# A change to a kernel

A Trainium2 kernel in raw Bass. Each change is traced through the code before it is run; then its result is given, and at the end why.

## The inputs

From the reference program:

~~~python
D_MODEL = 1024
BATCH = 1
SEQ = 1024
DEPTH = 1
N_MEM = 256
DN_HEADS = 4
DN_HEAD_DIM = 128
DN_CONV = 4
DN_CHUNK = 64
SA_HEADS = 4
SA_HEAD_DIM = 64
SA_KV_RANK = 128
IDX_HEADS = 8
IDX_DIM = 64
IDX_TOPK_MAX = 256
QBLOCK = 128
MEM_HEADS = 4
MEM_HEAD_DIM = 64
DN_WIDTH = DN_HEADS * DN_HEAD_DIM
SA_WIDTH = SA_HEADS * SA_HEAD_DIM
MEM_WIDTH = MEM_HEADS * MEM_HEAD_DIM
MIX_WIDTH = DN_WIDTH + SA_WIDTH + MEM_WIDTH
IN_SPLITS = (
    DN_WIDTH, DN_WIDTH, DN_WIDTH, DN_WIDTH, DN_HEADS, DN_HEADS,
    SA_WIDTH, SA_KV_RANK, SA_WIDTH, IDX_HEADS * IDX_DIM, IDX_DIM, IDX_HEADS,
    MEM_WIDTH, MEM_WIDTH,
)
IN_WIDTH = sum(IN_SPLITS)
DEEPNORM_ALPHA = (2.0 * DEPTH) ** 0.25
DEEPNORM_BETA = (8.0 * DEPTH) ** -0.25
LN_EPS = 1e-5
RMS_EPS = 1e-6
kernel_name = 'hybrid_deltanet_dsa_memory_deepnorm'
_drawn_inputs = setup_inputs
def setup_inputs(seed: int = 0) -> dict:
    key = jax.random.key(seed)
    ks = jax.random.split(key, 14)
    nrm = jax.random.normal
    x = nrm(ks[0], (BATCH, SEQ, D_MODEL), jnp.float32)
    mem = nrm(ks[1], (BATCH, N_MEM, D_MODEL), jnp.float32)
    w_in = nrm(ks[2], (DEPTH, D_MODEL, IN_WIDTH), jnp.float32) * D_MODEL ** -0.5
    v0 = 2 * DN_WIDTH
    w_in = w_in.at[:, :, v0:v0 + DN_WIDTH].multiply(DEEPNORM_BETA)
    conv_w = nrm(ks[3], (DEPTH, DN_CONV, 3 * DN_WIDTH), jnp.float32) * DN_CONV ** -0.5
    dn_a_log = jnp.log(jax.random.uniform(ks[4], (DEPTH, DN_HEADS), jnp.float32, 1.0, 16.0))
    dt = jnp.exp(jax.random.uniform(ks[5], (DEPTH, DN_HEADS), jnp.float32,
                                    float(np.log(1e-3)), float(np.log(1e-1))))
    dn_dt_bias = dt + jnp.log(-jnp.expm1(-dt))
    dn_norm_w = 1.0 + 0.02 * nrm(ks[6], (DEPTH, DN_HEAD_DIM), jnp.float32)
    kv_norm_w = 1.0 + 0.02 * nrm(ks[7], (DEPTH, SA_KV_RANK), jnp.float32)
    w_uk = nrm(ks[8], (DEPTH, SA_HEADS, SA_KV_RANK, SA_HEAD_DIM), jnp.float32) * SA_KV_RANK ** -0.5
    w_uv = nrm(ks[9], (DEPTH, SA_HEADS, SA_KV_RANK, SA_HEAD_DIM), jnp.float32) * (SA_KV_RANK ** -0.5 * DEEPNORM_BETA)
    w_mem_kv = nrm(ks[10], (DEPTH, D_MODEL, 2 * MEM_WIDTH), jnp.float32) * D_MODEL ** -0.5
    w_mem_kv = w_mem_kv.at[:, :, MEM_WIDTH:].multiply(DEEPNORM_BETA)
    w_out = nrm(ks[11], (DEPTH, MIX_WIDTH, D_MODEL), jnp.float32) * (MIX_WIDTH ** -0.5 * DEEPNORM_BETA)
    ln_g = 1.0 + 0.02 * nrm(ks[12], (DEPTH, D_MODEL), jnp.float32)
    ln_b = 0.02 * nrm(ks[13], (DEPTH, D_MODEL), jnp.float32)
    return {'x': x, 'mem': mem, 'w_in': w_in, 'conv_w': conv_w, 'dn_a_log': dn_a_log,
            'dn_dt_bias': dn_dt_bias, 'dn_norm_w': dn_norm_w, 'kv_norm_w': kv_norm_w,
            'w_uk': w_uk, 'w_uv': w_uv, 'w_mem_kv': w_mem_kv, 'w_out': w_out,
            'ln_g': ln_g, 'ln_b': ln_b}
def setup_inputs(seed=0):
    import zlib
    import numpy as np
    out = dict(_drawn_inputs(seed))
    spreads = {}
    factors = {'mem': 6.608,
     'dn_a_log': 2.915,
     'dn_norm_w': 59.472,
     'kv_norm_w': 26.665,
     'w_uk': 2.796,
     'w_mem_kv': 5.886,
     'ln_g': 8.359,
     'ln_b': 7.939}
    for name, (base, spread) in spreads.items():
        noise = np.random.default_rng([zlib.crc32(name.encode()), seed]).standard_normal(out[name].shape)
        drawn = base * np.exp(spread * noise) if base else spread * noise
        out[name] = __import__('jax').numpy.asarray(drawn.astype(out[name].dtype))
    for name, factor in factors.items():
        out[name] = (out[name] * factor).astype(out[name].dtype)
    return out
~~~

## The kernel

This version passes the check below. Parts that the changes do not touch are left out, as marked.

~~~python
from contextlib import ExitStack
import numpy as np
import concourse.bass as bass
from concourse import mybir
P = 128
SEQ, DM = 1024, 1024
NB = SEQ // P
KT = DM // P
NMEM = 256
DNH, DND = 4, 128
SAH, SAD, RANK = 4, 64, 128
IXH, IXD = 8, 64
TOPK = 256
DNW = DNH * DND
OFF, acc_ = {}, 0
for name_, width_ in (("qa", DNW), ("ka", DNW), ("va", DNW), ("za", DNW), ("ba", DNH), ("aa", DNH), ("qs", 256),
                      ("ckv", RANK), ("zs", 256), ("qi", IXH * IXD), ("ki", IXD), ("wi", IXH), ("qm", 256), ("zm", 256)):
    OFF[name_] = acc_
    acc_ += width_
ALPHA = 2.0 ** 0.25
LN_EPS, RMS_EPS = 1e-5, 1e-6
SLOPES = [2.0 ** (-8.0 * (i + 1) / SAH) for i in range(SAH)]
BIG = 1.0e30
TINY = 2.0 ** -126
N_SEL = NB - 2
FLOAT_BITS = 32
COUNT_GROUPS = ((7, 2), (6, 3), (5, 4))
NLEV = 7
BASE = 16
LEV0 = 4
N_MASKS = NLEV - LEV0
DIAG = P // BASE
LANES = NB * DIAG
DIAG_ROW = BASE * P + BASE
N_SIDE = 12
STAGED_MEM = ("kmT", "vm")
N_SLOTS = 3
BLOCK_ORDER = (3, 4, 2, 5, 1, 6, 0, 7)
SELECT_ORDER = (3, 4, 2, 5, 6, 7)
PLACE = {b: n for n, b in enumerate(BLOCK_ORDER)}
XS_W = SAH * (SEQ + P)
MIXT_AT = 10240
Q_HI_AT, Q_FIRST_AT, QM_FIRST_AT = 6656, 512, 1024
F32 = mybir.dt.float32
F32R = mybir.dt.float32r
BF16 = mybir.dt.bfloat16
U32 = mybir.dt.uint32
ALU = mybir.AluOpType
ACT = mybir.ActivationFunctionType
AX = mybir.AxisListType.X
C_ID, C_TRI, C_NEG, C_CAUS, C_ONE, C_LEV, C_KT = 0, 128, 256, 384, 512, 640, 640 + (NLEV - LEV0) * 128
C_BIT = C_KT + SEQ
C_ALL = C_BIT + 32
def shape_constants():
    c = np.zeros((P, C_ALL), np.float32)
    p, f = np.arange(P)[:, None], np.arange(P)[None, :]
    c[:, C_ID:C_ID + P] = p == f
    c[:, C_TRI:C_TRI + P] = p <= f
    c[:, C_NEG:C_NEG + P] = np.where(p <= f, 0.0, -BIG)
    c[:, C_CAUS:C_CAUS + P] = np.where(f <= p, 0.0, -BIG)
    c[:, C_ONE:C_ONE + P] = 1.0
    for i in range(LEV0, NLEV):
        s = 1 << i
        at = C_LEV + (i - LEV0) * P
        c[:, at:at + P] = (p // (2 * s) == f // (2 * s)) & (p % (2 * s) < s) & (f % (2 * s) >= s)
    c[:, C_KT:C_BIT] = np.arange(SEQ)[None, :] - p - (SEQ - P)
    c[:, C_BIT:] = (1 << np.arange(32, dtype=np.uint32)).view(np.float32)
    return c
def idx_chunks(b):
    w = (b + 1) * P
    return [(0, w)] if w <= 512 else [(0, w // 2), (w // 2, w)]
def score_at(b):
    return sum((i + 1) * P for i in range(2, b))
SCORE_W = score_at(NB)
N_SIDE_AHEAD = 16
N_LAST_FILLED = 5
LOW_BEHIND = 4
SELECT_RATE = 0.90
QUIET = ("fill", 1.5, 0)
MASK_KEYS = 1350
def make_plan():
    plan = []
    add = plan.append
    selection = [[("count", 0, NB - 1)]]
    selection += [[("count", it, b) for b in group] for it in range(1, FLOAT_BITS) for group in COUNT_GROUPS]
    selection += [[("reach", b)] for b in range(NB - 1, 2, -1)] + [[("reach", 2), ("threshold",)]]
    selection += [[("dm", b, i)] for b in SELECT_ORDER for i in range(6)]
    due = []
    def update():
        while due:
            add(due.pop(0))
    def select(n=1):
        done = 0
        while selection and done < n and not due:
            group = selection.pop(0)
            for e in group:
                add(e)
            if group[-1][0] == "count" and group[-1][2] == (COUNT_GROUPS[-1][-1] if group[-1][1] else NB - 1):
                due.append(("update", group[-1][1]))
            done += 1
        return done
    add(("split", "ki"))
    for i in range(KT):
        add(("x", 0, i))
    add(("split", "qi0"))
    add(("kiT", 0))
    add(("split", "qi1"))
    add(("qiT", 0, 0))
    for i in range(KT):
        add(("x", 1, i))
    add(("qiT", 1, 0))
    add(("kiT", 1))
    add(("split", "qi2"))
    add(("qiT", 0, 1))
    add(("split", "qi3"))
    add(("qiT", 1, 1))
    add(("qiT", 2, 0))
    add(("split", "ckv"))
    add(("qiT", 2, 1))
    add(("qiT", 3, 0))
    add(("split", "k0"))
    add(("qiT", 3, 1))
    add(("ckvT", 0))
    add(("smallT",))
    add(("wis",))
    add(("ckvT", 1))
    add(("cTok", 0))
    add(("cTok", 1))
    def part_of(h, part, second=(), fourth=()):
        units = [[("proj", h, part, t, s)] for t in range(2) for s in range(4)]
        units[1] = [*second, *units[1]]
        units[3] = [*fourth, *units[3]]
        if part < 2:
            units[3].append(("conv", h, part, 0, 0))
            units[4].append(("conv", h, part, 0, 1))
            units[7].append(("conv", h, part, 1, 0))
        if part == 0:
            units[0].append(("conv", h, 1, 1, 1))
        return units
    def value_part(h, rest):
        taps = [("tap", h, t, j) for t in range(2) for j in range(4)]
        return [*part_of(h, 2), *[[*u, tap] for u, tap in zip(rest, taps)], [("silu", h, 2)], *rest[len(taps):]]
    def head(h, rest):
        return [*part_of(h, 1), *part_of(h, 0, [("silu", h, 1)]), [("conv", h, 0, 1, 1), ("silu", h, 0)], *value_part(h, rest)]
    side = [[("side", g, t, s)] for g in range(N_SIDE) for t in range(2) for s in range(4)]
    add(("gate_inputs",))
    keys, queries = part_of(0, 1), part_of(0, 0, [("silu", 0, 1)])
    for i in range(4):
        keys[2 * i + 1].append(("latent_squares", i))
    queries[0].append(("gate_values",))
    queries[3] += [("tok", 0, a, 1) for a in range(2)]
    queries[6].append(("ksum", 0))
    first_work = [*keys, [("kmT",)], [("gates",)], *queries, [("conv", 0, 0, 1, 1), ("gate_sums",)], [("vm",)], [("silu", 0, 0)], []]
    n_units = len(first_work)
    index_tiles = [("idx", b, j, c) for b in range(2, NB) for c in range(len(idx_chunks(b))) for j in range(IXH)]
    for i, e in enumerate(index_tiles):
        add(e)
        if e[1] > 2 and e[2:] == (4, 0):
            add(("count", 0, e[1] - 1))
        if (n_units - len(first_work)) * len(index_tiles) < n_units * (i + 1):
            for u in first_work.pop(0):
                add(u)
    for unit in first_work:
        for u in unit:
            add(u)
    add(("gate_exps",))
    add(("knorm", 0))
    owed, silus = [0.0, 0], [0]
    first_block = BLOCK_ORDER[0]
    def mask_cost(e):
        return (e[1] + 1) * P * (2 if e[0] == "dm" and e[2] == 2 else 1)
    def masks(keys):
        owed[1] = min(owed[1] + keys, 2 * SEQ)
        while selection and not due and owed[1] >= mask_cost(selection[0][0]):
            owed[1] -= mask_cost(selection[0][0])
            select()
    def woven(steps, todo, rate=SELECT_RATE):
        steps = [s if isinstance(s, tuple) else ("fill", s, rate) for s in steps]
        whole, at, n_units = sum(s[1] for s in steps if s[0] == "fill"), 0, len(todo)
        for s in steps:
            if s[0] != "fill":
                add(s)
                continue
            at += s[1]
            owed[0] += s[2] or 0
            if s[2] is not None:
                update()
            while todo and n_units - len(todo) < n_units * at / whole:
                for e in todo.pop(0):
                    add(e)
                    silus[0] += e[0] == "silu"
            if selection and selection[0][0][0] != "count":
                if s[2]:
                    masks(int(MASK_KEYS * s[1]))
            elif silus[0] == 0 and s[2]:
                owed[0] -= select(int(owed[0] >= 1))
            silus[0] = 0
        assert not todo
    def scores(b, h):
        return [("sc", b, h, c) for c in range(len(idx_chunks(b)))]
    def pair(kind, h, *rest):
        return [(kind, h, a, *rest) for a in range(2)]
    def keys_in(h):
        return [*pair("tok", h, 1), ("ksum", h)]
    def keys_scaled(h):
        return [*pair("GB", h), ("KB", h, 0)], [("KB", h, 1)]
    def product(h):
        return [*pair("U", h), ("diag_out", h)]
    ahead = [*pair("GB", 0), 1, ("KB", 0, 0), ("KB", 0, 1), 1, 1, 1, *pair("KBT", 0), 1, 1, 1, *product(0), *[1] * 4, ("latent_scale",), ("base", 0), *[1] * 5, ("diag_back", 0), 2]
    woven(ahead, value_part(0, side[:N_SIDE_AHEAD]))
    side = side[N_SIDE_AHEAD:]
    for h in range(DNH):
        more = h + 1 < DNH
        after = h + 1
        steps = [*pair("At", h), *pair("tok", h, 0), ("diag_load", h)]
        steps += [1, 1, *pair("tok", h, 2), 1] if more else [("fill", 1, None)] * 2 + [*pair("tok", h, 2), ("fill", 1, None)]
        steps += [("fill", 1, 0)]
        for s in range(LEV0, NLEV):
            if not more and s == LEV0 + 2:
                steps += [("values", 0), ("values", 1)]
            steps += [*pair("M", h, s), *([("fill", 0, SELECT_RATE)] if s == LEV0 else []), 1.5, QUIET if s == NLEV - 1 and more else 1.5]
            if not more and s < NLEV - 1:
                steps += [("cT", s - LEV0)]
            if not more and s == NLEV - 1:
                steps += [("kh", 0, 0)]
            if s == NLEV - 1 and more:
                steps += [("knorm", after)]
            steps += pair("XY", h, s)
            if s == NLEV - 1 and more:
                steps += [*keys_scaled(after)[0], QUIET, *keys_scaled(after)[1], *pair("nw", h), QUIET]
            elif s == NLEV - 1:
                steps += [1.5, *pair("nw", h), 1.5]
            else:
                steps += [1.5, 1.5]
            if s == NLEV - 2 and more:
                steps += keys_in(after)
        steps += [1]
        for b in range(NB):
            if more:
                steps += {1: pair("KBT", after), 2: product(after), 4: [("base", after)], 6: [("diag_back", after)]}.get(b, [])
            if more or b < N_LAST_FILLED:
                if not more:
                    steps += [[("values", 3), ("q_first",), ("kh", 0, 1)], [], [("kh", 1, 0)], [("kh", 1, 1)], [("values", 2), ("qsplit", first_block), ("qsplit", BLOCK_ORDER[1])]][b]
                steps += [("scanV", h, b), 1.2, ("scanS", h, b), 1]
            else:
                n = b - N_LAST_FILLED
                steps += [("scanV", h, b), *scores(first_block, n), ("scanS", h, b), *(scores(first_block, 3) if b == NB - 1 else [])]
        if more:
            work, side = head(after, side[:16]), side[16:]
        else:
            work, side = side, []
        woven(steps, work, SELECT_RATE if more else 1.0)
    def attention(b):
        units = [[("mpT", b, 0)], [("mpT", b, 1)], *[[("pT", b, k)] for k in range(b + 1)]]
        units[min(3, b + 2)].append(("rinv", b))
        units += [[] for _ in range(max(0, 5 - len(units)))]
        for j in range(b // 2):
            units[min(2 * j + 5, len(units) - 1)].append(("weighted", b, j))
        return units
    def half_out(b, i):
        s0 = 2 * i
        pieces = [[("y", b, c, s0 + s)] for c in range(2) for s in range(2)]
        if i:
            return [[("mixT", b, i), ("mix_split", b, i)], [], [], [], [], *pieces]
        return [[("mixT", b, i)], [("mix_split", b, i)], [], [], *pieces]
    def merged(*queues):
        placed = sorted(((i + off) / (len(q) + off), qi, i) for qi, (off, q) in enumerate(queues) for i in range(len(q)))
        return [queues[qi][1][i] for _, qi, i in placed]
    update()
    while selection:
        select()
        update()
    last = BLOCK_ORDER[-1]
    for n, b in enumerate(BLOCK_ORDER):
        prev, nb = BLOCK_ORDER[n - 1] if n else None, BLOCK_ORDER[n + 1] if n + 1 < NB else None
        queues, held = [(0, attention(b))], []
        if n == 0:
            queues[0][1][2:2] = [[("msc", b, 0), ("msc", b, 1)], []]
            queues[0][1][0:2] = []
            queues[0][1][5:5] = [[("mpT", b, 0)], [("mpT", b, 1)]]
            queues[0][1][2].append(("finals",))
        if nb is not None:
            at = [scores(nb, h) for h in range(SAH)]
            at[1] = [*at[1], *([("qsplit", BLOCK_ORDER[n + 2])] if n + 2 < NB else [])]
            place = 2 if n else 4
            at[place:place] = [[("msc", nb, 0), ("msc", nb, 1)]]
            queues.append((0.5, at))
        if n == 1:
            before = half_out(prev, 0)
            after = half_out(prev, 1)
            out = [*before[:2], after[0], [], *[[("y", prev, c, s)] for c in range(2) for s in range(4)]]
        elif n:
            out = half_out(prev, 1)
        else:
            out = [[("split", f"out{i}")] for i in range(2)]
        if n:
            out[-1].append(("rstd", prev))
            mine = half_out(b, 0)
            if n == 1:
                for i, at_unit in enumerate((0, 0, 1, 2, 4, 5)):
                    out[at_unit].append(("split", f"out{i + 2}"))
                out[1].append(("deltanet_scale", b))
            else:
                add(("deltanet_scale", b))
            mine[2].append(("ln", prev))
            held = mine[-2:]
            queues.append((1, [*out, *mine[:-2]]))
        else:
            queues.append((4, out))
        for unit in merged(*queues):
            for e in unit:
                add(e)
        for unit in held[:1]:
            for e in unit:
                add(e)
        add(("norms", b))
        add(("memory", b))
        add(("weighted", b, b // 2))
        if n == 0:
            add(("deltanet_scale", b))
        for unit in held[1:]:
            for e in unit:
                add(e)
    for e in [*sum(half_out(last, 1), []), ("rstd", last), ("ln", last)]:
        add(e)
    assert plan.index(("scanS", DNH - 2, NB - 1)) < plan.index(("reach", 7))
    assert plan.index(("At", DNH - 1, 1)) < plan.index(("dm", SELECT_ORDER[0], 1))
    assert plan.index(("tok", DNH - 1, 1, 2)) < plan.index(("dm", SELECT_ORDER[0], 2))
    assert all(plan.index(("At", h - 1, 1)) < plan.index(("conv", h, 1, 0, 0)) for h in range(1, DNH))
    assert all(plan.index(("silu", h, 1)) < plan.index(("tok", h, 0, 1)) for h in range(DNH))
    return with_splits(plan)
def group_of(e):
    k = e[0]
    if k == "qiT":
        return f"qi{e[1]}"
    if k == "proj":
        return f"{'qkv'[e[2]]}{e[1]}"
    if k == "side":
        return f"side{e[1]}"
    return {"kiT": "ki", "kmT": "mk", "vm": "mv", "ckvT": "ckv"}.get(k)
def group_order(plan):
    return list(dict.fromkeys(g for g in map(group_of, plan) if g))
def with_splits(plan):
    groups = group_order(plan)
    steps, seen, used, late = [], set(), 0, []
    done = {e[1] for e in plan if e[0] == "split"}
    for e in plan:
        g = group_of(e)
        if g:
            used += 1
            if g not in seen:
                seen.add(g)
                used = 1
                for ahead in groups[len(seen):len(seen) + 1]:
                    if ahead not in done and ahead not in ("mk", "mv"):
                        steps.append(("split", ahead))
                        done.add(ahead)
                        late = [("low", ahead)]
# ... lines 359 to 368 left out
POOL_OF = {"kiT": "P", "qiT": "P", "ckvT": "P", "smallT": "P", "cTok": "P", "idx": "D", "gate_sums": "P",
# ... lines 370 to 372 left out
def tiles_of(e):
# ... lines 374 to 384 left out
    if k == "y":
        return [("Y", e[:3])] if e[3] == 0 else []
    if k == "scanV":
        return [("V", ("V", e[1], e[2]))]
    if k == "scanS":
        return [("S", ("S", e[1], e[2]))] * (e[2] < NB - 1) + [("R", ("O", e[1], e[2]))]
    if k == "tok":
        return [("L" if e[3] == 1 else "D", e)]
    return [(POOL_OF[k], e)] if k in POOL_OF else []
def group_columns():
    side = [OFF["qs"], OFF["qs"] + P, OFF["qm"], OFF["qm"] + P, *[OFF["za"] + i * P for i in range(4)],
            OFF["zs"], OFF["zs"] + P, OFF["zm"], OFF["zm"] + P]
    table = {"ki": [(OFF["ki"], IXD), (OFF["ba"], 2 * DNH), (OFF["wi"], IXH)], "ckv": [(OFF["ckv"], P)]}
    for i in range(4):
        table[f"qi{i}"] = [(OFF["qi"] + P * i, P)]
        for part in "qkv":
            table[f"{part}{i}"] = [(OFF[part + "a"] + P * i, P)]
    for i, at in enumerate(side):
        table[f"side{i}"] = [(at, P)]
    return table
N_KI = IXD + 2 * DNH + IXH
ROW_OF = {name: i for i, name in enumerate(group_columns())}
def build(nc, x, x_t, mem_t, w_groups, conv_t, dn_a_log, dn_dt_bias, dn_norm_w, kv_norm_w, wuk_r, w_uv, wmem_t, wout_t,
          ln_g, ln_b, consts, side_q, side_z, side_mem, side_o, diag_u, diag_x, diag_y, out, plan=None):
    plan = plan or make_plan()
    ctx = ExitStack()
    with ctx:
        def sb(name, cols):
            return ctx.enter_context(nc.sbuf_tensor(name, [P, cols], F32))
        def sb_r(name, cols):
            return ctx.enter_context(nc.sbuf_tensor(name, [P, cols], F32R))
        def sem(name):
            return ctx.enter_context(nc.semaphore(name))
# ... lines 418 to 420 left out
        def over(name, start, cols, dtype=F32):
            return nc.alloc_sbuf_tensor_at(name, [P, cols], dtype, offset=base + 4 * start)
# ... lines 423 to 456 left out
        arena = sb("arena", 24 * 512)
        wuk = sb("wuk", SAH * SAD)
        wuv = sb("wuv", SAH * SAD)
        cw = sb("cw", 48)
        rows = sb("rows", 128 + 1 + 8)
# ... lines 462 to 466 left out
        misc = sb("misc", 64)
# ... lines 468 to 484 left out
        def keys_of(h):
            return kst_last[:, :] if h == SAH - 1 else kst_[:, h * SEQ:(h + 1) * SEQ]
        qkv = qkvT[:, :].rearrange("p (a t) -> p a t", a=3)
        q_odd = arena[:, :].rearrange("p (a c) -> p a c", a=2)[:, :, 11 * 512:12 * 512]
# ... lines 489 to 496 left out
        def key_scale(h):
            return SAD ** -0.5 / SLOPES[h]
        def row(a, i):
            return arena[:, (12 * a + i) * 512:(12 * a + i + 1) * 512]
        def key_squares(h, a):
            return row(1, 3 + a) if h == 0 else row(a, R_KD[h % 2])
        def blk(ap, i):
            return ap[:, i * P:(i + 1) * P]
        def part_all(h, part):
            return q_odd if part == 0 and h % 2 else qkv[:, part, :].rearrange("p (a c) -> p a c", a=2)
        def part_block(h, part, b):
            return part_all(h, part)[:, b // 4, (b % 4) * P:(b % 4 + 1) * P]
        R_KBT, R_DEC, R_KBG, R_VB, R_U, R_ATT, R_X, R_Y = 1, 2, 3, 5, 6, 7, 8, 9
        R_UO, R_M1, R_NW, R_KB, R_QSQ = (1, 0), 2, 0, 8, 5
        R_KD = (4, 10)
        u_base, step_tmp = row(0, R_X)[0:LANES, 0:BASE * BASE], row(0, R_X)[0:LANES, BASE * BASE:BASE * BASE + BASE * BASE // 4]
        x_base, y_base = row(1, R_X)[0:LANES, 0:BASE * BASE], row(1, R_X)[0:LANES, BASE * BASE:2 * BASE * BASE]
        def both(i):
            return arena[:, :].rearrange("p (a c) -> p a c", a=2)[:, :, i * 512:(i + 1) * 512]
        def half_of(flat, a):
            blocks = flat.rearrange("(b r) -> b r", b=NB)[4 * a:4 * a + 4, 0:P * P]
            return blocks.rearrange("b (p c) -> p b c", p=P)
        def diagonal(flat):
            return flat.rearrange("(l r) -> l r", l=LANES)[:, 0:BASE * P].rearrange("l (k c) -> l k c", k=BASE)[:, :, 0:BASE]
        def av(at, n):
            return arena[:, at:at + n]
        def xs_of(b):
            at = 0 if PLACE[b] % 2 else XS_W - SAH * (b + 1) * P
            return av(at, SAH * (b + 1) * P).rearrange("p (h n) -> p h n", h=SAH)
        pTb = [*(av(XS_W + i * 512, 512) for i in range(3)), av(9728, 512)]
        values_of = [*(small[:, i * 256:(i + 1) * 256] for i in range(4)), wuk[:, :], cst[:, C_TRI:C_TRI + 256],
                     *(cst[:, C_ONE + i * 256:C_ONE + (i + 1) * 256] for i in range(2))]
        c_half = [row(t, R_KD[0]) for t in range(2)]
        def q_raw(n):
            return av(Q_FIRST_AT, 512) if n == 0 else (q_odd_ if n % 2 else q_even_)[:, :]
        def q_hi(n):
            return (q_hi_odd if n % 2 else q_hi_even)[:, :]
        def q_lo(n):
            return (q_first_lo if n == 0 else q_odd_lo if n % 2 else q_even_lo)[:, :]
        def q_mem(n):
            return av(QM_FIRST_AT, 256).rearrange("p (m t) -> p m t", m=2) if n == 0 else qmTv[:, 1 - n % 2]
# ... lines 538 to 555 left out
        def sums_of(n):
            return misc[:, 56:64] if n % 2 else misc[:, 32:40]
# ... lines 558 to 561 left out
        banks = [ctx.enter_context(nc.psum_tensor(f"bank{i}", [P, 512], F32)) for i in range(8)]
# ... lines 563 to 572 left out
        def ps(key):
            return banks[bank_of[key]]
        def vacated(key):
            return released_sem[bank_of[key]], use_of[key] - 1
        def first(key):
            return use_of[key] == 1
        def filled(key):
            return filled_sem[bank_of[key]], use_of[key]
        def released(key):
            return released_sem[bank_of[key]], use_of[key]
        def fill_of(key):
            return filled_sem[bank_of[key]]
        def release_of(key):
            return released_sem[bank_of[key]]
# ... lines 587 to 595 left out
        head_max_ready = sem("head_max_ready")
# ... lines 597 to 618 left out
        decays_ready = sem("decays_ready")
        exps_ready = sem("exps_ready")
        gate_steps_by_act = sem("gate_steps_by_act")
        latents_scaled = sem("latents_scaled")
# ... lines 623 to 666 left out
        gates_back = [sem(f"gates_loaded{i}") for i in range(2)]
        staged = [e for e in plan if e[0] in STAGED_MEM or e[0] == "side" and e[3] == 3]
        staged_at = {e: i for i, e in enumerate(staged)}
        x_sem = [sem(f"x_loaded{i}") for i in range(2 * KT // 2)]
# ... lines 671 to 680 left out
        def query_buffer(n):
            return 0 if n == 0 else 1 + n % 2
        def queries_loaded(n):
            return queries_back[query_buffer(n)], 32 * (1 if n == 0 else (n + 1) // 2)
        def mem_queries_loaded(n):
            return mem_queries_back[query_buffer(n)], 16 * (1 if n == 0 else (n + 1) // 2)
        def raw(name):
            at, n = 2048 * (place_of[name] % N_SLOTS), 256 if name in ("mk", "mv") else P
            return ring[:, at:at + KT * n].rearrange("p (k n) -> p k n", k=KT)
        def w_lo(name):
            at = 2048 * (place_of[name] % N_SLOTS)
            return ring_r[:, at:at + 1024].rearrange("p (k n) -> p k n", k=KT)
        def w_hi(name):
            at = 2048 * (place_of[name] % N_SLOTS) + 1024
            return ring_r[:, at:at + 1024].rearrange("p (k n) -> p k n", k=KT)
        def out_piece(view, name):
            j = int(name[3:])
            return view[:, 2 * (j % 4):2 * (j % 4) + 2, 512 * (j // 4):512 * (j // 4) + 512]
        block = ctx.enter_context(nc.Block())
        @block.sync
        def _(sp):
            xv = x.rearrange("a (b p) c -> (a b) p c", p=P)
            ov = out.rearrange("a (b p) c -> (a b) p c", p=P)
            def load(i):
                g = groups[i]
                if i >= N_SLOTS:
                    sp.wait_ge(*filled(last_use[groups[i - N_SLOTS]]))
                from_ = wmem_t[g == "mv"] if g in ("mk", "mv") else w_groups[ROW_OF[g]]
                sp.dma_start(raw(g), from_).then_inc(loaded_sem[i % N_SLOTS], 16)
            def load_x(h, i):
                cs = slice(2 * i, 2 * i + 2)
                sp.dma_start(x_raw[:, h, cs, :], x_t[:, h, cs, :]).then_inc(x_sem[h * KT // 2 + i], 16)
# ... lines 713 to 723 left out
            sp.dma_start(wuk[:, :], wuk_r).then_inc(latent_weights_loaded, 16)
            sp.dma_start(wuv[:, :].rearrange("p (h d) -> p h d", h=SAH), w_uv.rearrange("a h r d -> r (a h) d")).then_inc(latent_weights_loaded, 16)
            sp.dma_start(memT, mem_t).then_inc(m_sem, 16)
            sp.dma_start(nrmw, dn_norm_w.rearrange("a p -> p a")).then_inc(r_sem, 16)
# ... lines 728 to 734 left out
            def store_outputs(h):
                sp.wait_ge(*released(("O", h, NB - 1)))
                sp.dma_start(side_o[:, :, h * DND:(h + 1) * DND].rearrange("b p d -> p b d"), o_head).then_inc(o_stored, 16)
            def load_queries(n):
                cols = slice(BLOCK_ORDER[n] * P, (BLOCK_ORDER[n] + 1) * P)
                for i in range(2):
                    to = q_raw(n)[64 * i:64 * i + 64, :].rearrange("p (h t) -> p h t", h=SAH)
                    sp.dma_start(to, side_q[0:2, :, cols].rearrange("m (o d) t -> d (m o) t", o=2)).then_inc(queries_back[query_buffer(n)], 16)
                sp.dma_start(q_mem(n), side_q[2:4, :, cols].rearrange("m p t -> p m t")).then_inc(mem_queries_back[query_buffer(n)], 16)
            for e in plan:
# ... lines 745 to 778 left out
                if e[0] == "diag_load":
# ... lines 780 to 782 left out
                    for a in range(2):
                        sp.dma_start(row(a, R_Y).rearrange("p (b c) -> p b c", b=4), half_of(diag_y, a)).then_inc(y_base_loaded, 16)
                if e[0] == "scanS" and e[2] == NB - 1 and e[1] < DNH - 1:
                    store_outputs(e[1])
                if e == ("q_first",):
# ... lines 788 to 793 left out
            def load_gates(n):
                cols = slice(BLOCK_ORDER[n] * P, (BLOCK_ORDER[n] + 1) * P)
                sp.dma_start(zgT[:, n % 2], side_z[:, :, cols].rearrange("c p t -> p c t")).then_inc(gates_back[n % 2], 16)
            def load_outputs(n):
                sp.dma_start(mix[:, 0:DNW], side_o[BLOCK_ORDER[n]]).then_inc(o_back, 16)
# ... lines 799 to 818 left out
            for n, b in enumerate(BLOCK_ORDER):
                if n and n + 2 < NB:
                    sp.wait_ge(*filled(("msc", b, 1)))
                    sp.wait_ge(*filled(("sc", b, SAH - 1, len(idx_chunks(b)) - 1)))
                    load_queries(n + 2)
                if n:
# ... lines 825 to 843 left out
        def _(pe):
            def group(dst, pairs):
                for i, (w, r) in enumerate(pairs):
                    last = nc.tensor.matmul(dst, w, r, start=(i == 0), stop=(i == len(pairs) - 1))
                return last
            def project(dst, name, t, chunks):
                for c in chunks:
                    hi, lo = w_hi(name)[:, c, :], w_lo(name)[:, c, :]
                    xh, xl = x_hi[:, t, c, :], x_lo[:, t, c, :]
                    nc.tensor.matmul(dst, hi, xh, start=(c == 0), stop=False)
                    nc.tensor.matmul(dst, hi, xl, start=False, stop=False)
                    last = nc.tensor.matmul(dst, lo, xh, start=False, stop=(c == KT - 1))
                return last
            def tp(dst, src, n=P):
                return nc.tensor.transpose(dst, src, ident[0:n, 0:n])
            for e in plan:
                k = e[0]
                if k in ("kiT", "qiT", "ckvT"):
# ... lines 862 to 866 left out
                    for c in range(KT):
                        if k == "kiT" or k == "qiT" and t == 1:
                            pe.wait_ge(x_split, order["x", t, c])
                        last = project(ps(e)[:, :], group_of(e), t, (c,))
# ... lines 871 to 1033 left out
                elif k == "nw":
# ... lines 1035 to 1041 left out
                    last.then_inc(fill_of(e), 1)
                elif k == "scanV":
                    h, b = e[1:]
                    a, i = b // 4, b % 4
# ... lines 1046 to 1049 left out
                    if b:
                        if b == 1 or i == 0:
                            pe.wait_ge(*released(("nw", h, a)))
                        pe.wait_ge(*released(("S", h, b - 1)))
                        last = nc.tensor.matmul(ps(key)[:, 0:P], blk(row(a, R_NW), i), dn_s[:, (b % 2) * P:(b % 2 + 1) * P], start=False, stop=True)
                    last.then_inc(fill_of(key), 1)
                elif k == "scanS":
                    h, b = e[1:]
                    a, i = b // 4, b % 4
# ... lines 1059 to 1099 left out
                elif k == "pT":
                    b, kt = e[1:]
                    if kt == 0:
                        pe.wait_ge(exps_ready, SAH * (PLACE[b] + 1))
                    if not first(e):
                        pe.wait_ge(*vacated(e))
                    for h in range(SAH):
                        last = tp(ps(e)[:, h * P:(h + 1) * P], xs_of(b)[:, h, kt * P:(kt + 1) * P])
                    last.then_inc(fill_of(e), 1)
# ... lines 1109 to 1119 left out
                elif k == "weighted":
# ... lines 1121 to 1130 left out
                    for kt in range(2 * j, min(2 * j + 2, b + 1)):
                        weights = pTb[(order["pT", b, kt] - 1) % 4]
                        for h in range(SAH):
                            own = values_of[kt][:, h * SAD:(h + 1) * SAD]
                            last = nc.tensor.matmul(ps(key)[64 * (h % 2):64 * (h % 2) + 64, (h // 2) * P:(h // 2 + 1) * P], own,
# ... lines 1136 to 1151 left out
                elif k == "norms":
                    b = e[1]
                    pe.wait_ge(sums_inverted, PLACE[b] + 1)
                    if not first(e):
                        pe.wait_ge(*vacated(e))
                    for h in range(2 * SAH):
                        last = nc.tensor.matmul(ps(e)[64 * (h % 2):64 * (h % 2) + 64, (h // 2) * P:(h // 2 + 1) * P],
                                                rinv[:, h:h + 1].broadcast_to([P, 64]), ident, start=True, stop=True)
# ... lines 1160 to 1195 left out
        def _(dve):
            v = nc.vector
            dve_chain = ctx.enter_context(nc.semaphore("dve_chain"))
            steps = [0]
            def link(ins):
                steps[0] += 1
                ins.then_inc(dve_chain, 1)
                dve.wait_ge(dve_chain, steps[0])
            def bc(ap, n):
                return ap.unsqueeze(2).broadcast_to([P, ap.shape[1], n])
            def rep(ap, n):
                return ap.unsqueeze(1).broadcast_to([P, n, ap.shape[1]])
            def quad(ap):
                return ap.rearrange("p (b t) -> p b t", b=4)
            def scaled_by_decay(e, h, a, to):
                dve.wait_ge(*filled(e))
                dve.wait_ge(decays_scaled, 2 * h + a + 1)
                v.tensor_tensor(row(a, to), ps(e)[:, :], row(a, R_DEC), ALU.mult).then_inc(release_of(e), 1)
            def conv_tap(h, part, t, j):
                y = part_all(h, part)[:, t, :]
                at = 3 - j
                tap = cw[:, at * 12 + part * 4 + h:at * 12 + part * 4 + h + 1]
                shifted = hbuf[:, at + t * 512:at + (t + 1) * 512]
                if j == 0:
                    link(v.tensor_scalar(y, shifted, tap, None, ALU.mult))
                elif j < 3:
                    link(v.scalar_tensor_tensor(y, shifted, tap, y, ALU.mult, ALU.add))
                else:
                    v.scalar_tensor_tensor(y, shifted, tap, y, ALU.mult, ALU.add).then_inc(conv_done, 1)
            def add_outputs(h, b):
                key = ("O", h, b)
                o_ = o_head[:, b, :]
                if b == 0:
                    if h:
                        dve.wait_ge(o_stored, 16 * h)
                    dve.wait_ge(*filled(key))
                    last = v.tensor_copy(o_, ps(key)[:, P:2 * P])
                else:
                    dve.wait_ge(state_outputs_ready, h * (NB - 1) + b)
                    last = v.tensor_tensor(o_, o_, ps(key)[:, P:2 * P], ALU.add)
                last.then_inc(release_of(key), 1)
# ... lines 1237 to 1243 left out
            for e in plan:
# ... lines 1245 to 1432 left out
                    cols = slice(h * NB + 4 * a, h * NB + 4 * a + 4)
                    v.tensor_tensor(quad(row(a, R_VB)), quad(ps(e)[:, :]), bc(s_beta[:, cols], P), ALU.mult).then_inc(release_of(e), 1)
                elif k == "GB":
                    h, a = e[1:]
                    if (h, a) == (0, 0):
                        dve.wait_ge(scores_summed, seen["idx"])
                    dve.wait_ge(*filled(e))
                    v.tensor_tensor(quad(row(a, R_DEC)), quad(ps(e)[:, :]), rep(cst[:, C_NEG:C_NEG + P], 4), ALU.add).then_inc(release_of(e), 1)
                elif k == "U":
                    h, a = e[1:]
                    scaled_by_decay(e, h, a, R_U)
                elif k == "XY":
                    h, a, s = e[1:]
                    w = 1 << s
                    dve.wait_ge(*filled(e))
                    halves = "p (n t) -> p n t"
                    if s == NLEV - 1:
                        y_ = row(a, R_Y)[0:64, :].rearrange(halves, t=P)[:, :, 64:P]
                        v.tensor_tensor(y_, y_, ps(e)[0:64, 0:256].rearrange(halves, t=64), ALU.subtract).then_inc(release_of(e), 1)
                        continue
                    xh = row(a, R_X).rearrange(halves, t=2 * w)[:, :, 0:w]
                    v.tensor_tensor(xh, xh, ps(e)[:, 0:256].rearrange(halves, t=w), ALU.subtract)
                    yh = row(a, R_Y).rearrange(halves, t=2 * w)[:, :, w:2 * w]
                    v.tensor_tensor(yh, yh, ps(e)[:, 256:512].rearrange(halves, t=w), ALU.subtract).then_inc(release_of(e), 1)
                elif k == "scanV":
                    h, b = e[1:]
                    key = ("V", h, b)
                    dve.wait_ge(*filled(key))
                    v.tensor_copy(vnew[:, (b % 2) * P:(b % 2 + 1) * P], ps(key)[:, 0:P]).then_inc(release_of(key), 1)
                elif k == "scanS":
                    h, b = e[1:]
                    if b < NB - 1:
                        key = ("S", h, b)
                        dve.wait_ge(*filled(key))
                        new = dn_s[:, ((b + 1) % 2) * P:((b + 1) % 2 + 1) * P]
                        if b == 0:
                            last = v.tensor_copy(new, ps(key)[:, 0:P])
                        else:
                            last = v.scalar_tensor_tensor(new, dn_s[:, (b % 2) * P:(b % 2 + 1) * P], s_gl[:, h * NB + b:h * NB + b + 1],
                                                          ps(key)[:, 0:P], ALU.mult, ALU.add)
                        last.then_inc(release_of(key), 1)
                    if b:
                        add_outputs(h, b - 1)
                    if b == NB - 1:
                        add_outputs(h, b)
                elif k == "finals":
                    dve.wait_ge(kt_sem, 16)
                    dve.wait_ge(*filled(last_use[groups[-1]]))
                    v.tensor_tensor(dm01[:, 0:P], cst[:, C_KT + 7 * P:C_KT + 8 * P], cst[:, C_CAUS:C_CAUS + P], ALU.add)
                    v.tensor_copy(dm01[:, P:2 * P], cst[:, C_KT + 6 * P:C_KT + 7 * P])
                    link(v.tensor_tensor(dm01[:, 2 * P:3 * P], cst[:, C_KT + 7 * P:C_KT + 8 * P], cst[:, C_CAUS:C_CAUS + P], ALU.add))
                elif k == "dm":
                    b, stage_ = e[1:]
                    w = (b + 1) * P
                    one = slice(b - 2, b - 1)
                    d = score[:, score_at(b):score_at(b + 1)]
                    above, ties, rank = picked_above[:, 0:w], picked_ties[:, 0:w], tie_rank[:, 0:w]
                    if stage_ == 0:
                        link(v.tensor_scalar(above, d, candidate[:, one], 0.0, ALU.is_gt, ALU.add, accum_out=n_low[:, one]))
                    elif stage_ == 1:
                        link(v.tensor_scalar(ties, d, candidate[:, one], None, ALU.is_equal))
                    elif stage_ == 2:
                        v.tensor_scalar(n_off[:, one], n_low[:, one], -1.0, TOPK + 0.5, ALU.mult, ALU.add)
                        link(v.tensor_tensor_scan(rank, ties, ties, 0.0, ALU.add, ALU.max))
                    elif stage_ == 3:
                        link(v.scalar_tensor_tensor(ties, rank, n_off[:, one], ties, ALU.is_le, ALU.mult))
                    elif stage_ == 4:
                        link(v.scalar_tensor_tensor(ties, above, -1.0, ties, ALU.add, ALU.add))
                    else:
                        dve.wait_ge(kt_sem, 16)
                        kt0 = C_KT + (7 - b) * P
                        v.scalar_tensor_tensor(d, ties, BIG, cst[:, kt0:kt0 + w], ALU.mult, ALU.add).then_inc(keys_selected, 1)
                elif k == "sc":
                    b, h, c = e[1:]
                    lo, hi = idx_chunks(b)[c]
                    d = dm01[:, b * P:(2 * b + 1) * P] if b < 2 else score[:, score_at(b):score_at(b + 1)]
                    if (h, c) == (0, 0) and b >= 2:
                        dve.wait_ge(keys_selected, SELECT_ORDER.index(b) + 1)
                    dve.wait_ge(*filled(e))
                    v.tensor_tensor_reduce(xs_of(b)[:, h, lo:hi], d[:, lo:hi], ps(e)[:, 0:hi - lo], 1.0, -3.0e38, ALU.add, ALU.max,
                                                   mxp[:, 2 * h + c:2 * h + c + 1]).then_inc(release_of(e), 1)
                    if c == len(idx_chunks(b)) - 1:
                        dve.wait_ge(*released(e))
                        if c:
                            link(v.tensor_tensor(mxp[:, 2 * h:2 * h + 1], mxp[:, 2 * h:2 * h + 1], mxp[:, 2 * h + 1:2 * h + 2], ALU.max))
                        v.tensor_scalar(nmx[:, h:h + 1], mxp[:, 2 * h:2 * h + 1], -SLOPES[h], None, ALU.mult).then_inc(head_max_ready, 1)
                elif k == "msc":
                    b, i = e[1:]
                    dve.wait_ge(*filled(e))
                    link(v.tensor_reduce(mmx[:, 2 * i:2 * i + 2], ps(e)[:, :].rearrange("p (h n) -> p h n", h=2), AX, ALU.max))
                    v.tensor_scalar(mmx[:, 2 * i:2 * i + 2], mmx[:, 2 * i:2 * i + 2], -0.125, None, ALU.mult).then_inc(mem_max_ready, 1)
                elif k == "pT" and e[2] % 2:
                    dve.wait_ge(*filled(e))
                    v.tensor_copy(pTb[(order[e] - 1) % 4], ps(e)[:, :]).then_inc(release_of(e), 1)
                elif k == "mpT" and e[2] == 1:
                    dve.wait_ge(*filled(e))
                    v.tensor_copy(mpT[1], ps(e)[:, :]).then_inc(release_of(e), 1)
                elif k == "rinv":
                    b = e[1]
                    dve.wait_ge(exps_ready, SAH * (PLACE[b] + 1))
                    dve.wait_ge(*released(("msc", b, 0)))
                    dve.wait_ge(*released(("msc", b, 1)))
                    if PLACE[b]:
                        dve.wait_ge(*filled(("norms", BLOCK_ORDER[PLACE[b] - 1])))
                    v.reciprocal(rinv, sums_of(PLACE[b])).then_inc(sums_inverted, 1)
                elif k == "norms":
                    b = e[1]
                    dve.wait_ge(*filled(e))
                    dve.wait_ge(gates_back[PLACE[b] % 2], 16 * (PLACE[b] // 2 + 1))
                    gate = zgT[:, PLACE[b] % 2, 4:8, :]
                    v.tensor_tensor(gate, gate, quad(ps(e)[:, :]), ALU.mult).then_inc(release_of(e), 1)
                elif k == "mix_split":
                    b, i = e[1:]
                    part = slice(i * 512, (i + 1) * 512)
                    dve.wait_ge(mix_hi_ready, order["mixT", b, i])
                    v.tensor_tensor(mix_lo[:, part], mixT[i], mix_hi[:, part].bitcast(F32), ALU.subtract).then_inc(mix_split, 1)
                elif k == "mixT":
                    b, i = e[1:]
                    gate = zgT[:, PLACE[b] % 2, 4 * i:4 * i + 4, :]
                    if i == 0:
                        dve.wait_ge(*filled(e))
                        dve.wait_ge(gates_back[PLACE[b] % 2], 16 * (PLACE[b] // 2 + 1))
                        v.scalar_tensor_tensor(quad(mixT[0]), quad(ps(e)[:, :]), nrmw, gate, ALU.mult, ALU.mult).then_inc(release_of(e), 1)
                    else:
                        key = ("heads", b)
                        dve.wait_ge(*filled(key))
                        dve.wait_ge(*released(("norms", b)))
                        v.tensor_tensor(quad(mixT[1]), quad(ps(key)[:, :]), gate, ALU.mult).then_inc(release_of(key), 1)
                elif k == "y" and e[3] == 3:
                    b, i = e[1:3]
                    e = e[:3]
                    if i == 0:
                        dve.wait_ge(xr_sem, 16 * (PLACE[b] + 1))
                        if PLACE[b]:
                            dve.wait_ge(st_sem, 16 * PLACE[b])
                    dve.wait_ge(*filled(e))
                    yh = yres[:, i * 512:(i + 1) * 512]
                    v.scalar_tensor_tensor(yh, xres[:, i * 512:(i + 1) * 512], ALPHA, ps(e)[:, :], ALU.mult, ALU.add).then_inc(release_of(e), 1)
                    dve.wait_ge(*released(e))
                    link(v.bn_stats(bst[:, 6 * i:6 * i + 6], yh))
                    if i == 1:
                        v.bn_aggr(mv, bst).then_inc(ln_stats_ready, 1)
                elif k == "ln":
                    b = e[1]
                    dve.wait_ge(ln_rstd_refined, PLACE[b] + 1)
                    v.tensor_scalar(yres, yres, mv[:, 0:1], rstd, ALU.subtract, ALU.mult).then_inc(ln_scaled, 1)
                    if b == BLOCK_ORDER[-1]:
                        dve.wait_ge(ln_scaled, NB)
                        dve.wait_ge(ln_sem, 32)
                        link(v.tensor_tensor(yres, yres, lng, ALU.mult))
                        v.tensor_tensor(yres, yres, lnb, ALU.add).then_inc(row_finished, 1)
        @block.scalar
        def _(act):
            sc = nc.scalar
            act_chain = ctx.enter_context(nc.semaphore("act_chain"))
            steps = [0]
            def link(ins):
                steps[0] += 1
                ins.then_inc(act_chain, 1)
                act.wait_ge(act_chain, steps[0])
            def copy(dst, src, scale=1.0):
                return sc.activation(dst, src, ACT.Copy, scale=scale)
            def square_output(h, b):
                act.wait_ge(*released(("O", h, b)))
                if h or b:
                    act.wait_ge(output_squares_ready, h * NB + b)
                sc.activation(junk[:, :], o_head[:, b, :], ACT.Square,
                              accum_out=s_oss[:, b * 4 + h:b * 4 + h + 1]).then_inc(output_squares_ready, 1)
            silu_loaded = [False]
            def exp_ln_table():
                if silu_loaded[0]:
                    sc.preload_act_table_set("natural_log_exp_and_others")
                    silu_loaded[0] = False
            sc.preload_act_table_set("natural_log_exp_and_others")
            act.wait_ge(small_constants_set, 1)
            for e in plan:
                k = e[0]
                if k in ("silu", "side"):
                    silu_loaded[0] = silu_loaded[0] or k == "silu" or e[1] >= 4 and e[3] == 3
                elif k in ("gates", "gate_exps", "knorm", "GB", "sc", "finals"):
                    exp_ln_table()
# ... lines 1614 to 1745 left out
                elif k == "nw":
                    h, a = e[1:]
                    act.wait_ge(*filled(e))
                    copy(row(a, R_NW), ps(e)[:, :], -1.0).then_inc(release_of(e), 1)
                elif k == "scanS":
                    h, b = e[1:]
                    if b:
# ... lines 1753 to 1755 left out
                        copy(o_head[:, b, :], ps(("O", h, b))[:, 0:P], s_eG[:, h * NB + b:h * NB + b + 1]).then_inc(state_outputs_ready, 1)
                    if h or b:
                        square_output(*((h, b - 1) if b else (h - 1, NB - 1)))
                elif k == "finals":
# ... lines 1760 to 1766 left out
                elif k == "sc":
                    b, h, c = e[1:]
                    if c == len(idx_chunks(b)) - 1:
                        act.wait_ge(head_max_ready, SAH * PLACE[b] + h + 1)
                        p_ = xs_of(b)[:, h, :]
                        sc.activation(p_, p_, ACT.Exp, scale=SLOPES[h], bias=nmx[:, h:h + 1], accum_out=sums_of(PLACE[b])[:, h:h + 1]).then_inc(exps_ready, 1)
                elif k == "msc":
                    b, i = e[1:]
# ... lines 1775 to 1803 left out
        def _(pool):
            g = nc.gpsimd
            pool_chain = ctx.enter_context(nc.semaphore("pool_chain"))
            steps = [0]
            def link(ins):
                steps[0] += 1
                ins.then_inc(pool_chain, 1)
                pool.wait_ge(pool_chain, steps[0])
            def rep(ap, n):
                return ap.unsqueeze(1).broadcast_to([P, n, ap.shape[1]])
            def quad(ap):
                return ap.rearrange("p (b t) -> p b t", b=4)
            def bc(ap, n):
                return ap.unsqueeze(2).broadcast_to([P, ap.shape[1], n])
            def refine(root, x, scratch):
                link(g.tensor_tensor(scratch, root, root, ALU.mult))
                link(g.tensor_tensor(scratch, scratch, x, ALU.mult))
                link(g.tensor_scalar(scratch, scratch, -0.5, 1.5, ALU.mult, ALU.add))
                return g.tensor_tensor(root, root, scratch, ALU.mult)
            def mask_level(h, a, s):
                g.tensor_tensor(quad(row(a, R_UO[s % 2])), quad(row(a, R_U)), rep(cst[:, C_LEV + (s - LEV0) * P:C_LEV + (s - LEV0 + 1) * P], 4),
                                ALU.mult).then_inc(level_masked, 1)
            g.memset(both(R_KD[0]), 0.0).then_inc(zeros_set, 1)
            pool.wait_ge(c_sem, 16)
            for e in plan:
# ... lines 1829 to 1882 left out
                elif k == "qsplit":
# ... lines 1884 to 1889 left out
                    else:
                        before = BLOCK_ORDER[n - 2]
                        pool.wait_ge(*filled(("sc", before, SAH - 1, len(idx_chunks(before)) - 1)))
                    link(g.tensor_copy(q_hi(n), q_raw(n)))
                    g.tensor_tensor(q_lo(n), q_raw(n), q_hi(n).bitcast(F32), ALU.subtract).then_inc(head_queries_split, 1)
# ... lines 1895 to 1911 left out
def kernel(**inputs):
# ... lines 1913 to 1916 left out
    def by_chunks(a):
        return a.reshape(KT, P, -1).transpose(1, 0, 2)
# ... lines 1919 to 1926 left out
    laid = {"x": inputs["x"],
# ... lines 1928 to 1931 left out
            **{n: inputs[n] for n in ("dn_a_log", "dn_dt_bias", "dn_norm_w", "kv_norm_w")},
            "wuk_r": inputs["w_uk"][0].transpose(1, 0, 2).reshape(RANK, SAH * SAD),
            "w_uv": inputs["w_uv"],
            "wmem_t": _np.stack([w_mem[:, :, 0:256], w_mem[:, :, 256:512]]),
# ... lines 1936 to 1939 left out
    for name, a in laid.items():
        a = _np.ascontiguousarray(a)
        arrays[f"in_{name}"] = a
        args.append(nc.dram_tensor(f"in_{name}", a.shape, _mybir.dt.from_np(a.dtype), kind="ExternalInput").ap())
    for name, shape in (("side_q", (4, P, SEQ)), ("side_z", (KT, P, SEQ)), ("side_mem", (2, P, 2 * NMEM)), ("side_o", (NB, P, DNW)),
                        *((f"diag_{n}", (LANES * DIAG_ROW,)) for n in "uxy")):
        args.append(nc.dram_tensor(name, shape, _mybir.dt.float32, kind="Internal").ap())
    args.append(nc.dram_tensor("out_y", (1, SEQ, DM), _mybir.dt.float32, kind="ExternalOutput").ap())
# ... lines 1948 to 1951 left out
~~~

## The check

Each version is built for the chip and then run in the instruction-level simulator with its race detector on. The run must end, and the outputs must be finite and agree with the reference within bounds. A version can fail by a data race, a semaphore race, a deadlock, NaN or inf, wrong values, a read of memory that it has not written, or a refusal by the build. The simulator fills memory that was never written with NaN and refuses most reads of bytes that still belong to an earlier tile. The race detector takes semaphore waits and drains, with what follows from them, as order. Queue order serves between TensorE's matmuls and transposes, except in the row-tile case below; on another engine it does not order a compute instruction's write after an earlier compute instruction's read, whatever the distance. It also counts as data races, when nothing orders them, two engines on one PSUM bank and 32-partition quadrant, reads included; two matmuls from different row tiles of one tiling mode into one bank and quadrant; and two Pool instructions in which different Q7 cores both read or both write the same 16 partitions, the cores being counted from each operand's start partition. A wait on an engine's compute instruction covers its earlier compute instructions. Most reads of SBUF or PSUM bytes last written under another tensor's name are refused, padding included.

## Change 1, to the kernel above

~~~diff
--- before.py
+++ after.py
@@ -73,7 +73,6 @@
     return sum((i + 1) * P for i in range(2, b))
 SCORE_W = score_at(NB)
 N_SIDE_AHEAD = 16
-N_LAST_FILLED = 5
 LOW_BEHIND = 4
 SELECT_RATE = 0.90
 QUIET = ("fill", 1.5, 0)
@@ -238,13 +237,10 @@
         for b in range(NB):
             if more:
                 steps += {1: pair("KBT", after), 2: product(after), 4: [("base", after)], 6: [("diag_back", after)]}.get(b, [])
-            if more or b < N_LAST_FILLED:
-                if not more:
+            if not more:
+                if b < 5:
                     steps += [[("values", 3), ("q_first",), ("kh", 0, 1)], [], [("kh", 1, 0)], [("kh", 1, 1)], [("values", 2), ("qsplit", first_block), ("qsplit", BLOCK_ORDER[1])]][b]
-                steps += [("scanV", h, b), 1.2, ("scanS", h, b), 1]
-            else:
-                n = b - N_LAST_FILLED
-                steps += [("scanV", h, b), *scores(first_block, n), ("scanS", h, b), *(scores(first_block, 3) if b == NB - 1 else [])]
+            steps += [("scanV", h, b), 1.2, ("scanS", h, b), 1]
         if more:
             work, side = head(after, side[:16]), side[16:]
         else:
@@ -270,6 +266,9 @@
     while selection:
         select()
         update()
+    for h in range(SAH):
+        for e in scores(first_block, h):
+            add(e)
     last = BLOCK_ORDER[-1]
     for n, b in enumerate(BLOCK_ORDER):
         prev, nb = BLOCK_ORDER[n - 1] if n else None, BLOCK_ORDER[n + 1] if n + 1 < NB else None
~~~

### Trace

1. Hunks in order.
   - Hunk 1 deletes the constant `N_LAST_FILLED`.
   - Hunk 2 changes the last head (h = 3). All eight scan blocks now emit `("scanV"), 1.2, ("scanS"), 1`. Blocks 5 to 7 lose the interleaved `scores(first_block, n)` and the trailing `scores(first_block, 3)`. The list of `values`, `q_first`, `kh` and `qsplit` stays at b = 0..4.
   - Hunk 3 adds the four score groups of `first_block` after the `while selection` flush and before the block loop.
   - Touched through the plan: `xs_of(3)`, `mxp`, `nmx`, `sums_of(0)`, the PSUM banks of "sc", `filled_sem`/`released_sem`, `keys_selected`, `head_max_ready`, `exps_ready`. The placement of `side` and `dm` entries also moves.

2. Plan contents. `first_block` is 3 and `idx_chunks(3)` has w = 512, so one chunk. Before: `sc(3,0)` in b = 5, `sc(3,1)` in b = 6, `sc(3,2)` in b = 7, `sc(3,3)` at the end. After: `("sc",3,h,0)` for h = 0..3. The same four entries appear once each, in the same relative order, and the block loop emits `scores(nb, h)` only for later blocks. No duplicate and no loss.

3. Is `N_LAST_FILLED` still used? Both printed uses are gone. Lines 359 to 368 and others are not printed, and nothing printed outside `make_plan` refers to it. The inner list is indexed only for `b < 5` and has five entries, so there is no index error.

4. `woven` for h = 3. `whole` grows by 3 * 2.2 = 6.6. `todo` is the last 32 side units: 96 - 16 - 3*16 = 32, groups 8 to 11. On the last fill `at` is about `whole`. With 31 units popped, the test is 31 < 32*at/whole, true even under float rounding, so `assert not todo` holds. The effect is that side units stretch to the end of scan block 7 instead of ending with block 4.

5. Do stretched side units break a later consumer? Groups 8 to 11 still precede every main-loop entry. `finals` waits `filled(last_use[groups[-1]])` on DVE before writing `dm01`, and `groups[-1]` stays side11. The `q_first` load reads `side_q`, groups 0 to 3, which are the first 32 side units: 16 ahead plus head 0's 16. Their place is unchanged. Group order is also unchanged, so ring slots `place_of % N_SLOTS` keep their assignment. The splits in `with_splits` are partly left out.

6. Could side units now run after a buffer they read has been overwritten by `kh`, `values` or `qsplit`? Those among the scan blocks stand at b = 0, 2, 3, 4. Before the change, fills of 1.2 and 1 already followed the `qsplit` pair of b = 4, and with 32 units over roughly 30 units of fill some side units came after it. Later side units of the same kind read the same `x_hi`, `x_lo`, ring and staging. `values(3)` goes to `cst[C_ONE..]` columns 512 to 1023, and `values(2)` to `wuk` and `cst[C_TRI..]`, 128 to 383. None of these is an operand of `project`. The addresses behind `q_hi_even` and the `kh` destinations are left out.

7. Mask entries. `masks` may emit `dm` entries among the scan blocks. The final `while selection` still drains the rest. The assertions about `At`, `tok` and `reach` concern entries that precede the scans of head 3 or lie in head 2, so their order does not change. On DVE, `dm` touches `score`, `picked_*`, `tie_rank`, `n_low` and `n_off`. The stages are chained by `link`, and scan work on DVE uses `vnew`, `dn_s` and `o_head`. The storage of `picked_*` is not printed. The asserts place the first `dm` writes after the last readers they name, and the whole scan was already allowed to carry `dm` entries in b = 0..4.

8. `keys_selected`. `sc(3,0)` on DVE waits `keys_selected >= SELECT_ORDER.index(3)+1 = 1`. Now all six stage-5 instructions have been issued before it, so the value may reach 6. All increments come from DVE. `dm` of block 3 is first in `SELECT_ORDER`, so value 1 is its increment. Block 4's wait for 2 likewise follows all six. That is a monotonic threshold from one ordered queue, with completion chained by the linked stages of the next block. Not a semaphore race.

9. Arena bytes of `xs_of(3)`. `PLACE[3]` = 0, so at = 4608 - 4*4*128 = 2560, range 2560 to 4608. These are rows (0,5) to (0,8): `R_VB`, `R_U`, `R_ATT`, `R_X`. Scan blocks 0 to 3 of head 3 read row(0,·). Formerly the first write came after scan block 4 had begun; now it comes after `scanS(3,7)`. PE runs matmuls in order (the Trainium skill's TensorE page says they start and complete in program order), so DVE's `filled(e)` of `sc(3,0)` covers all row(0,·) reads by PE. No entry writes this region between old and new place: `KBT`, `U` and `base` for a next head are absent when `more` is false. Moving later only widens the margin.

10. Neighbouring reads: `q_raw(0)` at 512 to 1024 and `q_mem(0)` at 1024 to 1280. `xs_of(4)` occupies 0 to 2560. DVE writes it after `filled(("sc",4,0,0))`. The first main-loop unit carries `msc(3,0)`, `msc(3,1)` at position 0.5/n-like keys ahead of `sc(4,0)`, whose queue offset is 0.5. Merged keys: 0 for the msc unit against 0.5/(len+0.5) for the first score unit. PE therefore still reads `q_mem(0)` before `sc(4,0)` fills.

11. Semaphore counts. ACT waits `head_max_ready >= SAH*PLACE[3]+h+1` = 1, 2, 3, 4, and DVE increments once per h in that order. `exps_ready` reaches 4 and `pT(3,0)` waits for 4. `rinv` waits for 4 as well. Pool's `qsplit` of block 2 (n = 2) waits `filled(("sc",3,3,0))`, which stands before the main loop. Each of these waits still names an earlier plan entry or its own, so they close no cycle.

12. PSUM banks. `bank_of` and `use_of` are computed from the plan (that code is left out), and `vacated` is use - 1 of the same bank. The four `sc` tiles now follow back to back. Each is released by DVE at its own entry, after only the wait for its fill and the keys. DVE's lookahead `add_outputs(3,6)` and `add_outputs(3,7)` both happen at `scanS(3,7)`, before any `sc`. ACT's `square_output(3,7)` falls to `finals`, which holds no bank another engine awaits. No deadlock.

13. Activation tables. Side groups 8 to 11 with s = 3 set `silu_loaded`. ACT calls `exp_ln_table()` at `sc`, so `natural_log_exp_and_others` is loaded before the `Exp`. Scan work on ACT is `Copy` and `Square`, which the skill's ScalarE page lists among cheap functions found in every set (copy by name; square is not named). Side units already mixed with them for b < 5.

14. Scan waits. Removing `sc` between scans removes no printed wait the scan needs: `scanV` waits `released(("S", h, b-1))`, DVE waits `filled(key)`, and `add_outputs` waits `state_outputs_ready` and `o_stored`. None of these came through `sc`.

15. Weighing. No fault follows from the printed lines. The riskiest new access is the late side work beside scan blocks 5 to 7, on storage partly unprinted. For the moved scores, `dve.wait_ge(*filled(e))` closes the write into `xs_of(3)`. The change reads as an undoing of an overlap, costing time rather than correctness. The forecast is a pass.

Verdict before the run: it passes the check (chance of passing: 90 in 100).

### Result

The version failed with a data race.

~~~text
RaceCondition: Single-core race (core 0)
WRITE(misc) without proper synchronization with prior op READ(misc) which is Activation instruction #584, but this WRITE is only synchronized with Activation instructions through #582.
Prior Instruction I-8372 : ACT Activation wait:S[head_max_ready]>=1 out=[dt.float32@arena_set+2560:[[12288, 128], [1, 512]], dt.float32@misc_set+32:[[64, 128], [1, 1]]] in=[dt.float32@arena_set+2560:[[12288, 128], [1, 512]], dt.float32@misc_set+28:[[64, 128], [1, 1]], 0.25, 0] func=ActivationFunctionType.Exp  update:S[exps_ready]++1
Current Instruction I-6366 : DVE TensorScalarPtr wait:S[dve_chain]>=301 out=[dt.float32@misc_set+28:[[64, 128], [1, 1]]] in=[dt.float32@misc_set+20:[[64, 128], [1, 1]], -0.25] op0=AluOpType.mult reverse0=False op1=AluOpType.bypass reverse1=False apply_transpose=False is_tensor_scalar_addr=False is_scalar_tensor_tensor=False is_tensor_tensor_scan=False negate_second_output=False  update:S[head_max_ready]++1
~~~

## Trying a fix

ACT's `Exp` waits `head_max_ready` >= 1 and covers 512 keys, so it is head 0 of block 3; it reads its bias at `misc` column 28, which is `nmx[:, 0:1]`. DVE's write there, factor -0.25 = `-SLOPES[0]` after a `dve_chain` wait, is head 0 of block 4, whose 640 keys need two chunks. Nothing printed makes DVE wait for that `Exp`. Formerly the `state_outputs_ready` waits of `scanS(3,6)` and `scanS(3,7)` covered heads 0 to 2. Hunks 2 and 3 move every `Exp` behind those waits; `rinv` waits only after `sc(4,1)`, so head 1 is exposed too. A repair can order each `nmx` write after the previous block's `Exp` of that head. The write itself is the place: it serves every head and block.

~~~diff
--- before.py
+++ after.py
@@ -1515,4 +1515,6 @@
                         if c:
                             link(v.tensor_tensor(mxp[:, 2 * h:2 * h + 1], mxp[:, 2 * h:2 * h + 1], mxp[:, 2 * h + 1:2 * h + 2], ALU.max))
+                        if PLACE[b]:
+                            dve.wait_ge(exps_ready, SAH * (PLACE[b] - 1) + h + 1)
                         v.tensor_scalar(nmx[:, h:h + 1], mxp[:, 2 * h:2 * h + 1], -SLOPES[h], None, ALU.mult).then_inc(head_max_ready, 1)
                 elif k == "msc":
~~~

For block 4 the waits are for 1, 2, 3 and 4, exactly the increments of block 3's four `Exp` instructions; later blocks continue the count. ACT alone increments `exps_ready`, in plan order, and each awaited `Exp` stands earlier in the plan, so neither a deadlock nor a semaphore race should arise. The wait also covers ACT's late side work before `finals`. The remaining risk is a second fault on unprinted storage beside the stretched side units. Chance of passing: 85 in 100.

The patched version passed the check.

The pass confirms the missing order on `nmx`; the patched version was not run on a chip. The patch cures the fault and keeps the change. "so head 1 is exposed too" is false: `pT(3,0)`, key 0.25, precedes `sc(4,1)`, key about 0.27, so DVE's `filled` wait inherits PE's wait for four. Only head 0 of block 4 needed the wait there. The forecast on "late side work" guesses at left-out ACT lines.

## Why change 1 failed

The check's rule decides: waits, with what follows from them, order two engines, and DVE's later place in the plan does not. Before the change the scan's copies on ACT lent that order: `add_outputs(3,5)` waits `state_outputs_ready` for 3*7+5 = 26, a copy issued after the `Exp` of `sc(3,0)`. The Trainium skill's architecture overview calls unsynchronised concurrent access a real hazard, so a chip could read a wrong bias.

The trace in hindsight. Step 15's "No fault follows from the printed lines" is false, and so is its reading that the change costs "time rather than correctness". Step 11's counts are right, but it stopped short: "ACT waits `head_max_ready >= SAH*PLACE[3]+h+1`" shows that the bias is ready, not that it has been read before reuse.

Step 1 listed `nmx`, but no step followed its next write. Step 14 asked which waits "the scan needs" and missed what the scan's waits did for the scores.

The printed plan shows the gap. `("sc",4,0,...)` has merge key 0.5/5.5, about 0.09. `pT(3,0)`, whose PE wait is for `exps_ready` 4, has 2/8 = 0.25, and `rinv` has 3/8. So DVE reaches column 0 before either wait.

Step 12's statement that `square_output(3,7)` falls to `finals` rests on lines left out.

To carry over. When plan entries move past another phase, list each buffer they reuse (here `nmx`) and find the wait that orders the other engine's last read before the next write. It may have come from the phase they were interleaved with.
